# A change to a kernel

A Trainium2 kernel in Tile for eight cores. Each change is traced through the code before it is run; then its result is given, and at the end why.

## The inputs

From the reference program:

~~~python
D_MODEL = 1024
BATCH = 1
SEQ = 256
DEPTH = 2
GRID_W = 64
CTX_LEN = 256
D_FF = 2816
FFN_RES = 0.5
N_MOD = 9
EPS = 1e-6
CONV_CH = 512
CONV_GROUPS = 8
CONV_WIDTH = 31
NA_HEADS = 8
NA_HEAD_DIM = 64
NA_WIDTH = NA_HEADS * NA_HEAD_DIM
NA_WIN_R = 8
NA_WIN_C = 16
EVEN_IN = 2 * CONV_CH + 3 * NA_WIDTH
MIX_WIDTH = CONV_CH + NA_WIDTH
SC_WIDTH = D_MODEL
SC_CONV = 3
N_EVEN = (DEPTH + 1) // 2
N_ODD = DEPTH // 2
kernel_name = "hybrid_conformer_natten_shortconv_dit"
_first_inputs = setup_float32
_narrow_inputs = setup_float32
~~~

The reference program's inputs, by name, type and shape, before any split over the cores:

~~~text
x: bfloat16 [1, 256, 1024]
c: bfloat16 [1, 1024]
ctx: bfloat16 [1, 256, 1024]
c_ctx: bfloat16 [1024]
w_mod: bfloat16 [2, 1024, 9216]
b_mod: bfloat16 [2, 9216]
norm_g: bfloat16 [2, 6, 1024]
ff1_w_gu: bfloat16 [2, 1024, 5632]
ff1_w_down: bfloat16 [2, 2816, 1024]
ff2_w_gu: bfloat16 [2, 1024, 5632]
ff2_w_down: bfloat16 [2, 2816, 1024]
ev_w_in: bfloat16 [1, 1024, 2560]
ev_w_out: bfloat16 [1, 1024, 1024]
ev_dw_w: bfloat16 [1, 31, 512]
ev_dw_b: bfloat16 [1, 512]
ev_ln_g: bfloat16 [1, 512]
ev_ln_b: bfloat16 [1, 512]
ev_rpb: bfloat16 [1, 8, 15, 31]
od_w_in: bfloat16 [1, 1024, 3072]
od_conv_w: bfloat16 [1, 3, 1024]
od_w_out: bfloat16 [1, 1024, 1024]
~~~

## The kernel

This version passes the check below. Lines that stand in the diff are not repeated here, as marked.

~~~python
import numpy as np
import ml_dtypes
from concourse import mybir
import concourse.bass as bass
RG = [list(range(8))]
BF = mybir.dt.bfloat16
F32 = mybir.dt.float32
I32 = mybir.dt.int32
ALU = mybir.AluOpType
ACTF = mybir.ActivationFunctionType
AX = mybir.AxisListType
EPS = 1e-6
ALL8 = ("core_a", "core_b", "hbm")
MAGIC = 1597374464.0
C2, C1, C0 = 0.38859636, -1.278046, 1.88943646
RK1, RK2 = C1 / C2, C0 / C2
MS = (128, 128, 96)
def input_shard_spec():
    return {
        "ff1_w_down": (None, ALL8, None),
        "ff2_w_down": (None, ALL8, None),
        "ev_dw_w": (None, None, ALL8),
        "ev_dw_b": (None, ALL8),
        "ev_ln_g": (None, ALL8),
        "ev_ln_b": (None, ALL8),
        "ev_rpb": (None, ALL8, None, None),
        "od_conv_w": (None, None, ALL8),
        "od_w_out": (None, ALL8, None),
    }
def _consts():
    ident = np.eye(128, dtype=np.float32)
    anti = np.zeros((128, 128), np.float32)
    for q in range(128):
        anti[(q // 64) * 64 + 63 - (q % 64), q] = 1.0
    cen = np.tile(np.eye(64, dtype=np.float32) - 1.0 / 64.0, (2, 1))
    mask = np.zeros((128, 4, 64), np.float32)
    for p in range(128):
        w = 63 - (p % 64)
        cs = min(max(w - 8, 0), 64 - 16)
        for wk in range(64):
            if not (cs <= wk < cs + 16):
                mask[p, :, wk] = -1e30
    eps = np.zeros((128, 16), np.float32)
    tot = 1024.0 * EPS
    base = np.float32(np.float32(tot / 128).astype(ml_dtypes.bfloat16))
    eps[:, :] = base
# ... lines 47 to 53 stand in the diff
    from contextlib import ExitStack
    es = ExitStack()
    with es:
        pool = es.enter_context(tc.sbuf_pool(name="sb", bufs=1))
        rot = es.enter_context(tc.sbuf_pool(name="rot", bufs=2))
        pp = es.enter_context(tc.psum_pool(name="pp", bufs=1))
        dram = es.enter_context(tc.tile_pool(name="dr", bufs=1, space=bass.MemoryType.DRAM))
        pid = nc.sync.partition_id()
        def load(out, in_):
            return nc.sync.dma_start(out=out, in_=in_)
        def mm(out, lhsT, rhs, start, stop):
# ... lines 65 to 154 stand in the diff
        def rsqrt(src, n, parts=128, tag="rs"):
            y0 = rot.tile([128, n], I32, name=tag + "y0", tag=tag + "y0", bufs=1 if n > 16 else 2)
            nc.vector.tensor_scalar(y0[0:parts], src.bitcast(I32), -0.5, MAGIC, op0=ALU.mult, op1=ALU.add)
            yf = y0[0:parts].bitcast(F32)
            t = rot.tile([128, n], F32, name=tag + "t", tag=tag + "t", bufs=1 if n > 16 else 2)
            TT(t[0:parts], yf, yf, ALU.mult)
            TT(t[0:parts], t[0:parts], src, ALU.mult)
            nc.vector.scalar_tensor_tensor(t[0:parts], t[0:parts], RK1, t[0:parts], op0=ALU.add, op1=ALU.mult)
# ... lines 163 to 188 stand in the diff
        def svec(m1, g, nm):
            v = pool.tile([128, 8], F32, name=nm)
            nc.vector.scalar_tensor_tensor(v[:], m1, 1.0, g, op0=ALU.add, op1=ALU.mult)
            nc.vector.tensor_scalar(v[:], v[:], 32.0 * C2, None, op0=ALU.mult)
            return v
        def avec(m2, g, f, nm):
            v = pool.tile([128, 8], F32, name=nm)
# ... lines 196 to 201 stand in the diff
            junk = rot.tile([128, 1024], BF, name="junk", tag="big")
            for a in range(2):
                nc.scalar.activation(junk[:], t[:, a, :], ACTF.Square, accum_out=ss[:, a:a + 1])
            nc.vector.tensor_scalar(ss[:], ss[:], 1024.0 * EPS, None, op0=ALU.add)
            r = rsqrt(ss[:], 2, tag="rs0")
# ... lines 207 to 215 stand in the diff
                    nc.scalar.activation(h[:, k, :], ph[:], ACTF.Identity, bias=m0ev[:, 0, k, ci:ci + 1], scale=s0[:, k:k + 1])
# ... lines 217 to 223 stand in the diff
        for i, nm in enumerate(("x", "c")):
            for h in range(2):
                X[nm, h] = rot.tile([128, 8, 16], F32, name=f"X{nm}{h}", tag=f"X{nm}{h}")
                nc.vector.tensor_copy(X[nm, h][:], pso[:, :, i * 32 + h * 16:i * 32 + h * 16 + 16])
        def ffn(rhs, W, st):
            gu, dn = W
            hid = rot.tile([128, 3, 128], BF, name="hid", tag="hid", bufs=3)
            for i in range(3):
                M = MS[i]
                ps = pp.tile([128, 2, 128], F32, name="gups", tag="gu", bufs=3)
                for g in range(2):
                    for k in range(8):
                        mm(ps[0:M, g, :], gu[:, k, g * 352 + i * 128:g * 352 + i * 128 + M], rhs(k), k == 0, k == 7)
# ... lines 237 to 260 stand in the diff
            return r.unsqueeze(1).to_broadcast([128, 8, 16])
        def sumsq_rsqrt(sq):
            S = pp.tile([128, 16], F32, name="S", tag="S")
            mm(S[:], ones, epsr, True, False)
# ... lines 265 to 326 stand in the diff
        gsc = pool.tile([64, 1], F32, name="gsc")
        nc.vector.tensor_scalar(gsc[:], lnv[:, 1:2], C2, None, op0=ALU.mult)
        for t in range(2):
            nc.gpsimd.tensor_tensor(brev[t][:].rearrange("p r w -> p (r w)"), brev[t][:].rearrange("p r w -> p (r w)"), wmask, op=ALU.add)
        kk = pool.tile([64, 512], BF, name="kk")
        qq = pool.tile([64, 256], BF, name="qq")
        vv = pool.tile([128, 4, 64], BF, name="vv")
        xg = pool.tile([128, 288], BF, name="xg")
# ... lines 335 to 341 stand in the diff
                for g in range(2):
                    for k in range(8):
                        mm(ps[:, g, :], evw[:, k, 2 * g:2 * g + 2, :].rearrange("p a b -> p (a b)"), rhs(k), k == 0, k == 7)
                sgt = rot.tile([64, 128], F32, name="sgt", tag="sgt")
                nc.scalar.activation(sgt[:], ps[64:128, 0, :], ACTF.Tanh, scale=0.5)
                glu = rot.tile([64, 128], F32, name="glu", tag="glu")
                nc.vector.scalar_tensor_tensor(glu[:], sgt[:], 1.0, ps[0:64, 0, :], op0=ALU.add, op1=ALU.mult)
                nc.vector.tensor_scalar(xg[0:64, 15 + h * 128:143 + h * 128], glu[:], 0.5, None, op0=ALU.mult)
                lo = 0 if h else 1
                nc.vector.tensor_scalar(xg[64:128, h * 128 + lo - 1:h * 128 + 127], glu[:, lo:128], 0.5, None, op0=ALU.mult)
                nc.scalar.mul(qq[:, h * 128:(h + 1) * 128], ps[0:64, 1, :], 0.125)
                nc.vector.tensor_copy(kk[:, h * 128:(h + 1) * 128], ps[64:128, 1, :])
            else:
                for k in range(8):
# ... lines 356 to 362 stand in the diff
        ymix = pool.tile([128, 256], BF, name="ymix")
        for t in range(2):
            Sp = pp.tile([128, 512], F32, name="Sp", tag="gu", bufs=3)
            mm(Sp[:], qq[:, t * 128:(t + 1) * 128], kk[:], True, False)
            mm(Sp[:, 0:256], anti, brev[t][:].rearrange("p r w -> p (r w)"), False, True)
            nm_ = rot.tile([128, 1], F32, name="nmax", tag="nmax")
            nc.vector.tensor_reduce(nm_[:], Sp[:], axis=AX.X, op=ALU.max, negate=True)
            P = rot.tile([128, 512], BF, name="P", tag="P")
            den = rot.tile([128, 1], F32, name="den", tag="den")
            nc.scalar.activation(P[:], Sp[:], ACTF.Exp, bias=nm_[:], accum_out=den[:])
            rd = rot.tile([128, 1], F32, name="rd", tag="rd")
# ... lines 374 to 380 stand in the diff
            nc.vector.tensor_copy(pt[:], PT[:])
            yb = pp.tile([128, 128], F32, name="yb", tag="Y")
            for kt in range(4):
                mm(yb[64:128, :], vv[:, kt, :], pt[:, kt, :], kt == 0, kt == 3)
            nc.scalar.copy(ymix[64:128, t * 128:(t + 1) * 128], yb[64:128, :])
        cvp = pp.tile([64, 256], F32, name="cvp", tag="gu", bufs=3)
        for j in range(16):
            mm(cvp[:], cw[:, j, :], xg[:, j:j + 256], j == 0, j == 15)
        d2 = pool.tile([64, 256], BF, name="d2")
        nc.scalar.activation(d2[:], cvp[:], ACTF.Square, bias=cb[:])
        dd = pool.tile([64, 256], F32, name="dd")
        nc.vector.tensor_scalar(dd[:], cvp[:], cb[:], None, op0=ALU.add)
        vp = pp.tile([64, 256], F32, name="vp", tag="gu", bufs=3)
        mm(vp[:], o64[0:64, :], d2[:], True, True)
        vs = pool.tile([64, 256], F32, name="vs")
        nc.vector.tensor_scalar(vs[:], vp[:], EPS, None, op0=ALU.add)
# ... lines 397 to 471 stand in the diff
            nc.vector.tensor_copy(ot[:, 0:512], po[:, 0:512])
            nc.scalar.copy(ot[:, 512:1024], po[:, 512:1024])
            nc.sync.dma_start(out=outs[0][0, h * 128:(h + 1) * 128, :], in_=ot[:])
~~~

## The check

Each version is built for the chip and then run in the instruction-level simulator with its race detector on. The run must end, and the outputs must be finite and agree with the reference within bounds. A version can fail by a data race, a semaphore race, a deadlock, NaN or inf, wrong values, a read of memory that it has not written, or a refusal by the build. The simulator fills memory that was never written with NaN and refuses most reads of bytes that still belong to an earlier tile. Tile gives a tile its slot at its first write; tiles of one tag take their slots in the order in which the code first writes them, while other ready work may be reordered; a deadlock over slots is found when the kernel is built. The race detector takes semaphore waits and drains, with what follows from them, as order. Queue order serves between TensorE's matmuls and transposes, except in the row-tile case below; on another engine it does not order a compute instruction's write after an earlier compute instruction's read, whatever the distance. It also counts as data races, when nothing orders them, two engines on one PSUM bank and 32-partition quadrant, reads included; two matmuls from different row tiles of one tiling mode into one bank and quadrant; and two Pool instructions in which different Q7 cores both read or both write the same 16 partitions, the cores being counted from each operand's start partition. A wait on an engine's compute instruction covers its earlier compute instructions. Most reads of SBUF or PSUM bytes last written under another tensor's name are refused, padding included.

## Change 1, to the kernel above

~~~diff
--- before.py
+++ after.py
@@ -47,7 +47,7 @@
     eps[127, :] = tot - 127.0 * float(base)
     ones = np.ones((128, 128), np.float32)
     o64 = np.full((128, 64), 1.0 / 64.0, np.float32)
-    return np.concatenate([ident, anti, ones, mask.reshape(128, 256), cen, o64, eps], axis=1)
+    return np.concatenate([ident, ones, anti, mask.reshape(128, 256), cen, o64, eps], axis=1)
 def kernel(tc, ins, outs):
     nc = tc.nc
     x_in, ctx_in = ins["x"], ins["ctx"]
@@ -65,90 +65,115 @@
             nc.tensor.matmul(out, lhsT, rhs, start=start, stop=stop)
         def TT(out, a, b, op):
             nc.vector.tensor_tensor(out, a, b, op=op)
+        class Lazy:
+            def __init__(self, *a, **k):
+                self.a, self.t = (a, k), None
+            def __getitem__(self, i):
+                if self.t is None:
+                    self.t = rot.tile(*self.a[0], **self.a[1])
+                return self.t[i]
+        DEP = mybir.DependencyInfo(mybir.DependencyClass.Sync, mybir.DependencyReason.DATA)
+        todo = []
+        def pump(n, ev=None):
+            for _ in range(n):
+                if todo:
+                    ld = todo.pop(0)()
+                    if ev is not None:
+                        tc.add_manual_dep(ld.ins, ev.ins.name, DEP, reason="pace")
         cvals = _consts().astype(ml_dtypes.bfloat16)
         cdram = nc.inline_tensor(cvals, name="ctab")
         ctab = pool.tile([128, cvals.shape[1]], BF, name="ctab")
+        ctb2 = pool.tile([128, 256], BF, name="ctb2")
         cc_row = pool.tile([16, 128], BF, name="cc_row")
-        load(cc_row[0:8, :], ins["c"][0, :].rearrange("(t f) -> t f", t=8))
-        load(cc_row[8:16, :], ins["c_ctx"][:].rearrange("(t f) -> t f", t=8))
-        load(ctab[:], cdram[:, :])
+        nc.scalar.dma_start(out=cc_row[0:8, :], in_=ins["c"][0, :].rearrange("(t f) -> t f", t=8))
+        nc.scalar.dma_start(out=cc_row[8:16, :], in_=ins["c_ctx"][:].rearrange("(t f) -> t f", t=8))
+        load(ctb2[:], cdram[:, 0:256])
         o = 0
         def cut(n):
             nonlocal o
             a = ctab[:, o:o + n]
             o += n
             return a
-        ident, anti, ones, wmask, cen, o64, epsr = [cut(n) for n in (128, 128, 128, 256, 64, 64, 16)]
-        def wm_load(l, lo, n, nm):
-            t = rot.tile([128, 8, n], BF, name=nm, tag="wm0" if n == 256 else "wm", bufs=1)
+        _id, _on, anti, wmask, cen, o64, epsr = [cut(n) for n in (128, 128, 128, 256, 64, 64, 16)]
+        ident, ones = ctb2[:, 0:128], ctb2[:, 128:256]
+        def wm_tile(l, lo, n, nm):
+            t = Lazy([128, 8, n], BF, name=nm, tag="sh0" if n == 256 else "wm", bufs=1)
             b = pool.tile([1, n], BF, name=nm + "b")
-            load(t[:], ins["w_mod"][l, :, bass.ds(pid * n + lo, n)].rearrange("(k p) n -> p k n", p=128))
-            load(b[:], ins["b_mod"][l:l + 1, bass.ds(pid * n + lo, n)])
-            return t, b
-        wm0 = wm_load(0, 0, 256, "wm0")
+            src = ins["w_mod"][l].rearrange("(k p) n -> p k n", p=128)
+            def ld(ks):
+                return lambda: load(t[:, ks, :], src[:, ks, bass.ds(pid * n + lo, n)])
+            return (t, b), [lambda: load(b[:], ins["b_mod"][l:l + 1, bass.ds(pid * n + lo, n)])], ld
+        wm0, ldb, ld = wm_tile(0, 0, 256, "wm0")
+        ld(slice(0, 8))()
+        ldb[0]()
         xt = {}
+        tokt = Lazy([128, 2, 2, 1024], BF, name="tok", tag="sh1", bufs=1)
         for nm, src in (("x", x_in), ("c", ctx_in)):
-            t = pool.tile([128, 2, 1024], BF, name="tok_" + nm)
-            load(t[:], src[0, :, :].rearrange("(a p) n -> p a n", p=128))
+            t = tokt[:, len(xt)]
+            for a in range(2):
+                load(t[:, a, :], src[0, a * 128:(a + 1) * 128, :])
             xt[nm] = t
         gn = pool.tile([96, 128], BF, name="gn")
         load(gn[:], ins["norm_g"].rearrange("l j (t f) -> (l j t) f", f=128))
         def ffn_w(l, which):
-            gu = pool.tile([128, 8, 704], BF, name=f"gu{l}{which}")
+            gu = pool.tile([128, 8, 704], BF, name=f"gu{l}{which}") if (l, which) != (1, 2) else Lazy([128, 8, 704], BF, name="gu12", tag="sh1", bufs=1)
             dn = pool.tile([128, 3, 1024], BF, name=f"dn{l}{which}")
             src = ins[f"ff{which}_w_gu"][l].rearrange("(k p) n -> p k n", p=128)
-            for kh in range(2):
-                ks = slice(kh * 4, kh * 4 + 4)
-                load(gu[:, ks, 0:352], src[:, ks, bass.ds(pid * 352, 352)])
-                load(gu[:, ks, 352:704], src[:, ks, bass.ds(pid * 352 + 2816, 352)])
+            for g in range(2):
+                for kh in range(2):
+                    ks = slice(kh * 4, kh * 4 + 4)
+                    todo.append(lambda ks=ks, g=g: load(gu[:, ks, g * 352:g * 352 + 352], src[:, ks, bass.ds(pid * 352 + g * 2816, 352)]))
             dsrc = ins[f"ff{which}_w_down"][l]
-            load(dn[:, 0:2, :], dsrc[0:256, :].rearrange("(a p) n -> p a n", p=128))
-            load(dn[0:96, 2, :], dsrc[256:352, :])
+            todo.append(lambda: load(dn[:, 0:2, :], dsrc[0:256, :].rearrange("(a p) n -> p a n", p=128)))
+            todo.append(lambda: load(dn[0:96, 2, :], dsrc[256:352, :]))
             return gu, dn
         W01 = ffn_w(0, 1)
-        wm1 = wm_load(0, 2048, 896, "wm1")
+        wm1, ldb, ld = wm_tile(0, 2048, 896, "wm1")
+        todo += ldb + [ld(slice(2 * i, 2 * i + 2)) for i in range(4)]
         own = pool.tile([64, 1024], BF, name="own")
         for i, src in enumerate((x_in, ctx_in)):
             for h in range(2):
-                load(own[i * 32 + h * 16:i * 32 + h * 16 + 16, :], src[0, bass.ds(pid * 16 + h * 128, 16), :])
+                todo.append(lambda i=i, h=h, src=src: load(own[i * 32 + h * 16:i * 32 + h * 16 + 16, :], src[0, bass.ds(pid * 16 + h * 128, 16), :]))
+        todo.append(lambda: load(ctab[:], cdram[:, :]))
         evw = pool.tile([128, 8, 5, 64], BF, name="evw")
         esrc = ins["ev_w_in"][0].rearrange("(k p) n -> p k n", p=128)
         for j in range(5):
-            load(evw[:, :, j, :], esrc[:, :, bass.ds(pid * 64 + 512 * j, 64)])
+            todo.append(lambda j=j: load(evw[:, :, j, :], esrc[:, :, bass.ds(pid * 64 + 512 * j, 64)]))
         evo = pool.tile([128, 1024], BF, name="evo")
-        load(evo[0:64, :], ins["ev_w_out"][0, bass.ds(pid * 64, 64), :])
-        load(evo[64:128, :], ins["ev_w_out"][0, bass.ds(pid * 64 + 512, 64), :])
+        for j in range(2):
+            todo.append(lambda j=j: load(evo[64 * j:64 * j + 64, :], ins["ev_w_out"][0, bass.ds(pid * 64 + 512 * j, 64), :]))
         dww = pool.tile([16, 128], BF, name="dww")
         nc.gpsimd.memset(dww[:], 0.0)
-        load(dww[0:16, 0:64], ins["ev_dw_w"][0, 0:16, :])
-        load(dww[0:15, 64:128], ins["ev_dw_w"][0, 16:31, :])
+        todo.append(lambda: load(dww[0:16, 0:64], ins["ev_dw_w"][0, 0:16, :]))
+        todo.append(lambda: load(dww[0:15, 64:128], ins["ev_dw_w"][0, 16:31, :]))
         lnr = pool.tile([3, 64], BF, name="lnr")
-        load(lnr[0:1, :], ins["ev_dw_b"][:, :])
-        load(lnr[1:2, :], ins["ev_ln_g"][:, :])
-        load(lnr[2:3, :], ins["ev_ln_b"][:, :])
+        for i, nm in enumerate(("ev_dw_b", "ev_ln_g", "ev_ln_b")):
+            todo.append(lambda i=i, nm=nm: load(lnr[i:i + 1, :], ins[nm][:, :]))
         tp = pool.tile([15, 128], BF, name="tp")
         nc.gpsimd.memset(tp[:], 0.0)
-        load(tp[:, 48:79], ins["ev_rpb"][0, 0, :, :])
+        todo.append(lambda: load(tp[:, 48:79], ins["ev_rpb"][0, 0, :, :]))
         tpd = dram.tile([15, 128], BF, name="tpd")
-        load(tpd[:, :], tp[:])
+        todo.append(lambda: load(tpd[:, :], tp[:]))
         brev = [pool.tile([128, 4, 64], BF, name=f"brev{t}") for t in range(2)]
         for r in range(4):
             s = tpd[:, :]
             ap = bass.AP(s.tensor, s.offset + (7 - r) * 128, [[1, 64], [128, 4], [1, 64]])
-            load(brev[r // 2][(r % 2) * 64:(r % 2) * 64 + 64, :, :], ap)
+            todo.append(lambda r=r, ap=ap: load(brev[r // 2][(r % 2) * 64:(r % 2) * 64 + 64, :, :], ap))
+        n_early = len(todo)
         W02 = ffn_w(0, 2)
-        wm2 = wm_load(1, 0, 1152, "wm2")
+        wm2, ldb, ld = wm_tile(1, 0, 1152, "wm2")
+        todo += ldb + [ld(slice(i, i + 1)) for i in range(8)]
         W11 = ffn_w(1, 1)
-        odw = pool.tile([128, 8, 3, 128], BF, name="odw")
+        odw = Lazy([128, 8, 3, 128], BF, name="odw", tag="sh2", bufs=1)
         osrc = ins["od_w_in"][0].rearrange("(k p) n -> p k n", p=128)
         for j in range(3):
-            load(odw[:, :, j, :], osrc[:, :, bass.ds(pid * 128 + 1024 * j, 128)])
+            todo.append(lambda j=j: load(odw[:, :, j, :], osrc[:, :, bass.ds(pid * 128 + 1024 * j, 128)]))
         odo = pool.tile([128, 1024], BF, name="odo")
-        load(odo[:], ins["od_w_out"][0, :, :])
+        todo.append(lambda: load(odo[:], ins["od_w_out"][0, :, :]))
         ocw = pool.tile([3, 128], BF, name="ocw")
-        load(ocw[:], ins["od_conv_w"][0, :, :])
+        todo.append(lambda: load(ocw[:], ins["od_conv_w"][0, :, :]))
         W12 = ffn_w(1, 2)
-        ps = pp.tile([128, 16], BF, name="ps_c", tag="misc")
+        ps = pp.tile([128, 16], BF, name="ps_c", tag="Y")
         nc.tensor.transpose(ps[:], cc_row[:], ident[0:16, 0:16])
         sc = pool.tile([128, 2, 8], BF, name="sc")
         nc.scalar.activation(sc[:].rearrange("p c k -> p (c k)"), ps[:], ACTF.Silu)
@@ -163,26 +188,27 @@
             out = rot.tile([128, n], F32, name=tag + "o", tag=tag + "o", bufs=1 if n > 16 else 2)
             nc.vector.scalar_tensor_tensor(out[0:parts], t[0:parts], RK2, yf, op0=ALU.add, op1=ALU.mult)
             return out
-        def gather(out, in_, pattern, stream, kind):
+        def gather(out, in_, pattern, stream, kind, ev=None, n=0):
             with tc.collective(replica_groups=RG, shared_outs=[out], sems=1, stream=stream) as cc:
                 (recv,) = cc.sems
                 inc = cc.remote_dma_broadcast_einops(out, in_, remote_sem=recv, **{kind: pattern})
                 cc.wait_inc(recv, inc, acquire=[out])
-        def modvec(wm, n, nm, stream):
+            pump(n, ev)
+        def modvec(wm, n, nm, stream, npump=0):
             t, b = wm
             nch = n // 128
-            ps = pp.tile([128, nch, 2], F32, name="ps_" + nm, tag="misc")
+            ps = pp.tile([128, nch, 2], F32, name="ps_" + nm, tag="Y")
             for j in range(nch):
                 for k in range(8):
                     mm(ps[:, j, :], t[:, k, j * 128:(j + 1) * 128], sc[:, :, k], k == 0, False)
                 mm(ps[:, j, :], b[0:1, j * 128:(j + 1) * 128], ones[0:1, 0:2], False, True)
             s = pool.tile([128, nch, 2], F32, name="s_" + nm)
-            nc.vector.tensor_copy(s[:], ps[:])
+            evi = nc.vector.tensor_copy(s[:], ps[:])
             ev = pool.tile([128, 8, nch, 2], F32, name="e_" + nm)
-            gather(ev[:], s[:], "R p n c -> S p R n c", stream, "repeat")
+            gather(ev[:], s[:], "R p n c -> S p R n c", stream, "repeat", evi, npump)
             return ev[:].rearrange("p r n c -> p (r n) c").rearrange("p (k t) c -> p k t c", t=8)
-        m0ev = modvec(wm0, 256, "m0", "mod")
-        psg = pp.tile([128, 96], BF, name="ps_g", tag="misc")
+        m0ev = modvec(wm0, 256, "m0", "mod", n_early)
+        psg = pp.tile([128, 96], BF, name="ps_g", tag="Y")
         nc.tensor.transpose(psg[:], gn[:], ident[0:96, 0:96])
         gT = pool.tile([128, 12, 8], F32, name="gT")
         nc.vector.tensor_copy(gT[:].rearrange("p j t -> p (j t)"), psg[:])
@@ -196,6 +222,7 @@
             nc.vector.scalar_tensor_tensor(v[:], m2, 32.0 * C2 * f, g, op0=ALU.mult, op1=ALU.mult)
             return v
         hfirst = {}
+        h0t = Lazy([128, 2, 8, 256], BF, name="h0", tag="sh2", bufs=1)
         for ci, nm in enumerate(("x", "c")):
             t = xt[nm]
             ss = pool.tile([128, 2], F32, name="ss_" + nm)
@@ -207,9 +234,9 @@
             for a in range(2):
                 nc.vector.tensor_scalar(t[:, a, :], t[:, a, :], r[:, a:a + 1], None, op0=ALU.mult)
             s0 = svec(m0ev[:, 1, :, ci], gT[:, 0, :], "s0_" + nm)
-            h = pool.tile([128, 8, 256], BF, name="h0_" + nm)
+            h = h0t[:, ci]
             for k in range(8):
-                ph = pp.tile([128, 256], BF, name="ph", tag="dn", bufs=2)
+                ph = pp.tile([128, 256], BF, name="ph", tag="dn", bufs=3)
                 for a in range(2):
                     nc.tensor.transpose(ph[:, a * 128:(a + 1) * 128], t[:, a, k * 128:(k + 1) * 128], ident)
                 if k % 2:
@@ -217,7 +244,7 @@
                 else:
                     nc.vector.tensor_scalar(h[:, k, :], ph[:], s0[:, k:k + 1], m0ev[:, 0, k, ci:ci + 1], op0=ALU.mult, op1=ALU.add)
             hfirst[nm] = h
-        pso = pp.tile([128, 8, 64], BF, name="ps_own", tag="misc")
+        pso = pp.tile([128, 8, 64], BF, name="ps_own", tag="Y")
         for k in range(8):
             nc.tensor.transpose(pso[:, k, :], own[:, k * 128:(k + 1) * 128], ident[0:64, 0:64])
         X = {}
@@ -237,24 +264,26 @@
                 sg = rot.tile([128, 128], F32, name="sg", tag="sg", bufs=3)
                 nc.scalar.activation(sg[0:M], ps[0:M, 0, :], ACTF.Silu)
                 TT(hid[0:M, i, :], sg[0:M], ps[0:M, 1, :], ALU.mult)
-            return down(lambda i: hid[0:MS[i], i, :], lambda i, j: dn[0:MS[i], i, j * 128:(j + 1) * 128], 3, st)
-        def down(rhs, lhs, nk, st):
+            return down(lambda i: hid[0:MS[i], i, :], lambda i, j: dn[0:MS[i], i, j * 128:(j + 1) * 128], 3, st, 1)
+        def down(rhs, lhs, nk, st, n=0):
             snd = rot.tile([128, 8, 8, 16], BF, name="snd" + st, tag="snd" + st, bufs=2 if st in "AB" else 1)
-            for q in range(2):
-                ps = pp.tile([128, 4, 128], F32, name="dnps", tag="dn", bufs=2)
-                for j in range(4):
-                    for i in range(nk):
-                        mm(ps[:, j, :], lhs(i, q * 4 + j), rhs(i), i == 0, i == nk - 1)
-                o = snd[:, :, q * 4:(q + 1) * 4, :].rearrange("p d j t -> p j d t")
-                i_ = ps[:].rearrange("p j (d t) -> p j d t", t=16)
-                if q == 0:
-                    nc.scalar.copy(o, i_)
+            js = ((0, 1, 2), (3, 4, 5), (6, 7))
+            ps = [pp.tile([128, len(g), 128], F32, name="dnps", tag="dn", bufs=3) for g in js]
+            for part in ([list(range(nk - 1))] if nk > 1 else []) + [[nk - 1]]:
+                for g, p in zip(js, ps):
+                    for jj, j in enumerate(g):
+                        for i in part:
+                            mm(p[:, jj, :], lhs(i, j), rhs(i), i == 0 and (jj == 0 or nk == 1), i == nk - 1 and (jj == len(g) - 1 or nk == 1))
+            for gi, (g, p) in enumerate(zip(js, ps)):
+                o = snd[:, :, g[0]:g[-1] + 1, :].rearrange("p d j t -> p j d t")
+                i_ = p[:].rearrange("p j (d t) -> p j d t", t=16)
+                if gi % 2 == 0:
+                    evi = nc.scalar.copy(o, i_)
                 else:
-                    nc.vector.tensor_copy(o, i_)
+                    evi = nc.vector.tensor_copy(o, i_)
             rcv = rot.tile([128, 8, 128], BF, name="rcv" + st, tag="rcv" + st, bufs=2 if st in "AB" else 1)
-            gather(rcv[:], snd[:].rearrange("p d j t -> p d (j t)"), "R p S f -> S p R f", st, "rearrange")
+            gather(rcv[:], snd[:].rearrange("p d j t -> p d (j t)"), "R p S f -> S p R f", st, "rearrange", evi, n)
             return rcv
-        hvt = {}
         def bc_t(v):
             return v.unsqueeze(2).to_broadcast([128, 8, 16])
         def bc_k(r):
@@ -265,62 +294,125 @@
             for k in range(8):
                 mm(S[:], ones, sq[:, k, :], False, k == 7)
             return rsqrt(S[:], 16)
-        def post(rcv, key, a):
+        def newX(key):
+            return rot.tile([128, 8, 16], F32, name=f"X{key[0]}{key[1]}", tag=f"X{key[0]}{key[1]}")
+        def sumY(rcv):
             Y = pp.tile([128, 8, 16], F32, name="Y", tag="Y")
             for s in range(8):
                 mm(Y[:].rearrange("p k t -> p (k t)"), ident, rcv[:, s, :], s == 0, s == 7)
-            sq = rot.tile([128, 8, 16], BF, name="sq", tag="sq")
-            nc.scalar.activation(sq[:], Y[:], ACTF.Square)
-            Z = rot.tile([128, 8, 16], F32, name="Z", tag="Z")
+            return Y
+        def t16(nm, dt=F32):
+            return rot.tile([128, 8, 16], dt, name=nm, tag=nm)
+        def square(src):
+            sq = t16("sq", BF)
+            nc.scalar.activation(sq[:], src, ACTF.Square)
+            return sq
+        def post(rcv, key, a):
+            Y = sumY(rcv)
+            sq = square(Y[:])
+            Z = t16("Z")
             TT(Z[:], Y[:], bc_t(a[:]), ALU.mult)
             r = sumsq_rsqrt(sq)
             TT(Z[:], Z[:], bc_k(r[:]), ALU.mult)
-            Xn = rot.tile([128, 8, 16], F32, name=f"X{key[0]}{key[1]}", tag=f"X{key[0]}{key[1]}")
+            Xn = newX(key)
             TT(Xn[:], Z[:], X[key][:], ALU.add)
             X[key] = Xn
-        def pre(key, s, m0, st):
-            sq = rot.tile([128, 8, 16], BF, name="sq", tag="sq")
-            nc.scalar.activation(sq[:], X[key][:], ACTF.Square)
-            G = rot.tile([128, 8, 16], F32, name="G", tag="G")
+        def hv_tile(st):
+            return rot.tile([128, 8, 8, 16], BF, name="hv" + st, tag="hv" + st, bufs=2 if st in "AB" else 1)
+        def post_pre(rcv, key, a, s, m0, st, n=0):
+            post(rcv, key, a)
+            sq = square(X[key][:])
+            G = t16("G")
             TT(G[:], X[key][:], bc_t(s[:]), ALU.mult)
             r = sumsq_rsqrt(sq)
             TT(G[:], G[:], bc_k(r[:]), ALU.mult)
             hs = rot.tile([128, 8, 16], BF, name="hs" + st, tag="hs" + st)
-            TT(hs[:], G[:], bc_t(m0), ALU.add)
-            hv = rot.tile([128, 8, 8, 16], BF, name="hv" + st, tag="hv" + st, bufs=2 if st in "AB" else 1)
-            gather(hv[:].rearrange("p r k t -> p r (k t)"), hs[:].rearrange("p k t -> p (k t)"), "R p f -> S p R f", st, "repeat")
-            hvt[key] = hv
-            return lambda k: hv[:, :, k, :]
+            evi = nc.vector.tensor_tensor(hs[:], G[:], bc_t(m0), op=ALU.add)
+            hv = hv_tile(st)
+            gather(hv[:].rearrange("p r k t -> p r (k t)"), hs[:].rearrange("p k t -> p (k t)"), "R p f -> S p R f", st, "repeat", evi, n)
+            return hv
+        def post_send(rcv, key, a, s, sa, st, n=0):
+            Xs = t16("Xs")
+            TT(Xs[:], X[key][:], bc_t(s[:]), ALU.mult)
+            Y = sumY(rcv)
+            sq = square(Y[:])
+            Zs = t16("Zs")
+            TT(Zs[:], Y[:], bc_t(sa[:]), ALU.mult)
+            Z = t16("Z")
+            TT(Z[:], Y[:], bc_t(a[:]), ALU.mult)
+            r = sumsq_rsqrt(sq)
+            TT(Zs[:], Zs[:], bc_k(r[:]), ALU.mult)
+            hs = rot.tile([128, 8, 16], BF, name="hs" + st, tag="hs" + st)
+            evi = nc.vector.tensor_tensor(hs[:], Zs[:], Xs[:], op=ALU.add)
+            hv = hv_tile(st)
+            gather(hv[:].rearrange("p r k t -> p r (k t)"), hs[:].rearrange("p k t -> p (k t)"), "R p f -> S p R f", st, "repeat", evi, n)
+            TT(Z[:], Z[:], bc_k(r[:]), ALU.mult)
+            Xn = newX(key)
+            TT(Xn[:], Z[:], X[key][:], ALU.add)
+            X[key] = Xn
+            r2 = sumsq_rsqrt(square(Xn[:]))
+            rx = rot.tile([128, 8, 16], F32, name="rx" + st, tag="rx" + st)
+            gather(rx[:], r2[:], "R p f -> S p R f", "r" + st, "repeat")
+            return hv, rx[:].rearrange("p r t -> p (r t)")
+        def bias_cols(m0, lhs, ms, nm):
+            n = len(ms)
+            mb = pool.tile([128, 8], BF, name="mb_" + nm)
+            nc.vector.tensor_copy(mb[:], m0)
+            ps = pp.tile([128, n], F32, name="psb_" + nm, tag="S")
+            for i, M in enumerate(ms):
+                for k in range(8):
+                    mm(ps[0:M, i:i + 1], lhs(k, i), mb[:, k:k + 1], k == 0, k == 7)
+            out = pool.tile([128, n], F32, name="bc_" + nm)
+            for i, M in enumerate(ms):
+                nc.vector.tensor_copy(out[0:M, i:i + 1], ps[0:M, i:i + 1])
+            return out
+        def ffn_s(hv, rx, bias, W, st, n=0):
+            gu, dn = W
+            hid = rot.tile([128, 3, 128], BF, name="hid", tag="hid", bufs=3)
+            for i in range(3):
+                M = MS[i]
+                ps = pp.tile([128, 2, 128], F32, name="gups", tag="gu", bufs=3)
+                for g in range(2):
+                    for k in range(8):
+                        mm(ps[0:M, g, :], gu[:, k, g * 352 + i * 128:g * 352 + i * 128 + M], hv[:, :, k, :], k == 0, k == 7)
+                tg = rot.tile([128, 2, 128], F32, name="tg", tag="tg", bufs=2)
+                for g in range(2):
+                    TT(tg[0:M, g, :], ps[0:M, g, :], rx[0:M, :], ALU.mult)
+                sg = rot.tile([128, 128], F32, name="sg", tag="sg", bufs=3)
+                nc.scalar.activation(sg[0:M], tg[0:M, 0, :], ACTF.Silu, bias=bias[0:M, i:i + 1])
+                nc.vector.scalar_tensor_tensor(hid[0:M, i, :], tg[0:M, 1, :], bias[0:M, 3 + i:4 + i], sg[0:M], op0=ALU.add, op1=ALU.mult)
+            return down(lambda i: hid[0:MS[i], i, :], lambda i, j: dn[0:MS[i], i, j * 128:(j + 1) * 128], 3, st, n)
+        def ffn_bias(m0, W, nm):
+            return bias_cols(m0, lambda k, i: W[0][:, k, (i // 3) * 352 + (i % 3) * 128:(i // 3) * 352 + (i % 3) * 128 + MS[i % 3]], MS + MS, nm)
         ST = {("x", 0): "A", ("x", 1): "B", ("c", 0): "C", ("c", 1): "D"}
         LAT = [("x", 0), ("x", 1)]
         keys = LAT + [("c", 0), ("c", 1)]
+        hm = {}
         rcv = {}
+        m1ev = None
         for key in keys:
             h = hfirst[key[0]]
+            ci = 0 if key[0] == "x" else 1
             rcv[key] = ffn(lambda k, h=h, key=key: h[:, k, key[1] * 128:(key[1] + 1) * 128], W01, ST[key])
-            if key == ("x", 1):
+            if m1ev is None:
                 m1ev = modvec(wm1, 896, "m1", "mod")
-        a0 = {nm: avec(m1ev[:, 0, :, ci], gT[:, 1, :], 0.5, "a0" + nm) for ci, nm in enumerate("xc")}
-        s1 = {nm: svec(m1ev[:, 2, :, ci], gT[:, 2, :], "s1" + nm) for ci, nm in enumerate("xc")}
-        hm = {}
-        for key in keys:
-            ci = 0 if key[0] == "x" else 1
-            post(rcv[key], key, a0[key[0]])
-            hm[key] = pre(key, s1[key[0]], m1ev[:, 1, :, ci], ST[key])
-        psw = pp.tile([128, 16], BF, name="ps_w", tag="misc")
+                a0 = {nm: avec(m1ev[:, 0, :, ci], gT[:, 1, :], 0.5, "a0" + nm) for ci, nm in enumerate("xc")}
+                s1 = {nm: svec(m1ev[:, 2, :, ci], gT[:, 2, :], "s1" + nm) for ci, nm in enumerate("xc")}
+            hm[key] = post_pre(rcv[key], key, a0[key[0]], s1[key[0]], m1ev[:, 1, :, ci], ST[key], 1)
+        psw = pp.tile([128, 16], BF, name="ps_w", tag="Y")
         nc.tensor.transpose(psw[:], dww[:], ident[0:16, 0:16])
         wT = pool.tile([128, 16], F32, name="wT")
         nc.vector.tensor_copy(wT[:], psw[:])
         cw = pool.tile([128, 16, 64], BF, name="cw")
         for j in range(16):
             nc.gpsimd.tensor_scalar(cw[:, j, :], cen, wT[:, j:j + 1], None, op0=ALU.mult)
-        psl = pp.tile([64, 3], BF, name="ps_l", tag="misc")
+        psl = pp.tile([64, 3], BF, name="ps_l", tag="Y")
         nc.tensor.transpose(psl[:], lnr[:], ident[0:3, 0:3])
         lnb16 = pool.tile([64, 3], BF, name="lnb16")
         nc.vector.tensor_copy(lnb16[:], psl[:])
         lnv = pool.tile([64, 3], F32, name="lnv")
         nc.vector.tensor_copy(lnv[:], psl[:])
-        psb = pp.tile([64, 1], F32, name="ps_b", tag="misc")
+        psb = pp.tile([64, 1], F32, name="ps_b", tag="Y")
         mm(psb[:], cen[0:64, :], lnb16[:, 0:1], True, True)
         cb = pool.tile([64, 1], F32, name="cb")
         nc.vector.tensor_copy(cb[:], psb[:])
@@ -335,7 +427,8 @@
         nc.gpsimd.memset(xg[:], 0.0)
         for key in keys:
             h = key[1]
-            rhs = hm[key]
+            hv = hm[key]
+            rhs = lambda k, hv=hv: hv[:, :, k, :]
             lat = key[0] == "x"
             ps = pp.tile([128, 3, 128], F32, name="evps", tag="gu", bufs=3)
             if lat:
@@ -356,7 +449,7 @@
                     mm(ps[0:64, 1, :], evw[:, k, 3, :], rhs(k), k == 0, k == 7)
                 nc.vector.tensor_copy(kk[:, 256 + h * 128:256 + (h + 1) * 128], ps[0:64, 1, :])
             hc = rot.tile([128, 8, 8, 16], BF, name="hc", tag="big")
-            nc.vector.tensor_copy(hc[:].rearrange("p k r t -> p r k t"), hvt[key][:])
+            nc.vector.tensor_copy(hc[:].rearrange("p k r t -> p r k t"), hv[:])
             for k in range(8):
                 mm(ps[:, 2, 0:64], hc[:, k, :, :].rearrange("p r t -> p (r t)"), evw[:, k, 4, :], k == 0, k == 7)
             nc.scalar.copy(vv[:, (0 if lat else 2) + h, :], ps[:, 2, 0:64])
@@ -374,7 +467,7 @@
             nc.vector.reciprocal(rd[:], den[:])
             dg = rot.tile([128, 128], BF, name="dg", tag="dg")
             nc.vector.tensor_scalar(dg[:], ident, rd[:], None, op0=ALU.mult)
-            PT = pp.tile([128, 4, 128], F32, name="PT", tag="dn", bufs=2)
+            PT = pp.tile([128, 4, 128], F32, name="PT", tag="dn", bufs=3)
             for kt in range(4):
                 mm(PT[:, kt, :], P[:, kt * 128:(kt + 1) * 128], dg[:], True, True)
             pt = rot.tile([128, 4, 128], BF, name="pt", tag="pt")
@@ -397,75 +490,85 @@
         rv = rsqrt(vs[:], 256, parts=64, tag="rsc")
         TT(dd[:], dd[:], rv[0:64], ALU.mult)
         nc.scalar.activation(ymix[0:64, :], dd[:], ACTF.Silu, bias=lnv[:, 2:3], scale=gsc[:])
+        def mulvec(x, y, nm):
+            v = pool.tile([128, 8], F32, name=nm)
+            TT(v[:], x[:], y[:], ALU.mult)
+            return v
         a1 = avec(m1ev[:, 3, :, 0], gT[:, 3, :], 1.0, "a1")
         s2 = svec(m1ev[:, 5, :, 0], gT[:, 4, :], "s2")
+        sa1 = mulvec(a1, s2, "sa1")
         a2 = avec(m1ev[:, 6, :, 0], gT[:, 5, :], 0.5, "a2")
         for key in LAT:
             h = key[1]
-            rcv[key] = down(lambda i, h=h: ymix[:, h * 128:(h + 1) * 128], lambda i, j: evo[:, j * 128:(j + 1) * 128], 1, ST[key])
-        for key in LAT:
-            post(rcv[key], key, a1)
-            hm[key] = pre(key, s2, m1ev[:, 4, :, 0], ST[key])
-        m2ev = modvec(wm2, 1152, "m2", "mod")
-        L1 = {}
-        for k3 in range(3):
-            L1["s", k3] = svec(m2ev[:, 3 * k3 + 1, :, 0], gT[:, 6 + 2 * k3, :], f"ls{k3}")
-            L1["a", k3] = avec(m2ev[:, 3 * k3 + 2, :, 0], gT[:, 7 + 2 * k3, :], 1.0 if k3 == 1 else 0.5, f"la{k3}")
-        psc = pp.tile([128, 3], BF, name="ps_oc", tag="misc")
+            rcv[key] = down(lambda i, h=h: ymix[:, h * 128:(h + 1) * 128], lambda i, j: evo[:, j * 128:(j + 1) * 128], 1, ST[key], 1)
+            hm[key] = post_send(rcv[key], key, a1, s2, sa1, ST[key], 1)
+        b02 = ffn_bias(m1ev[:, 4, :, 0], W02, "f02")
+        psc = pp.tile([128, 3], BF, name="ps_oc", tag="Y")
         nc.tensor.transpose(psc[:], ocw[:], ident[0:3, 0:3])
         ocT = pool.tile([128, 3], F32, name="ocT")
         nc.vector.tensor_copy(ocT[:], psc[:])
         ocd = pool.tile([128, 3, 128], BF, name="ocd")
         for j in range(3):
             nc.gpsimd.tensor_scalar(ocd[:, j, :], ident, ocT[:, j:j + 1], None, op0=ALU.mult)
+        m2ev = None
+        L1 = {}
         for key in LAT:
-            rcv[key] = ffn(hm[key], W02, ST[key])
+            rcv[key] = ffn_s(*hm[key], b02, W02, ST[key], 1)
+            if m2ev is None:
+                m2ev = modvec(wm2, 1152, "m2", "mod")
+                for k3 in range(3):
+                    L1["s", k3] = svec(m2ev[:, 3 * k3 + 1, :, 0], gT[:, 6 + 2 * k3, :], f"ls{k3}")
+                    L1["a", k3] = avec(m2ev[:, 3 * k3 + 2, :, 0], gT[:, 7 + 2 * k3, :], 1.0 if k3 == 1 else 0.5, f"la{k3}")
+                sa2 = mulvec(a2, L1["s", 0], "sa2")
+                sa3 = mulvec(L1["a", 0], L1["s", 1], "sa3")
+                sa4 = mulvec(L1["a", 1], L1["s", 2], "sa4")
+            hm[key] = post_send(rcv[key], key, a2, L1["s", 0], sa2, ST[key], 2)
+        b11 = ffn_bias(m2ev[:, 0, :, 0], W11, "f11")
         for key in LAT:
-            post(rcv[key], key, a2)
-            hm[key] = pre(key, L1["s", 0], m2ev[:, 0, :, 0], ST[key])
-        for key in LAT:
-            rcv[key] = ffn(hm[key], W11, ST[key])
-        for key in LAT:
-            post(rcv[key], key, L1["a", 0])
-            hm[key] = pre(key, L1["s", 1], m2ev[:, 3, :, 0], ST[key])
+            rcv[key] = ffn_s(*hm[key], b11, W11, ST[key], 2)
+            hm[key] = post_send(rcv[key], key, L1["a", 0], L1["s", 1], sa3, ST[key], 2)
+        bo = bias_cols(m2ev[:, 3, :, 0], lambda k, i: odw[:, k, i, :], (128, 128, 128), "od")
         cx = pool.tile([128, 258], BF, name="cx")
         nc.gpsimd.memset(cx[:], 0.0)
         bg = pool.tile([128, 256], F32, name="bg")
         for key in LAT:
             h = key[1]
-            rhs = hm[key]
-            ps = pp.tile([128, 3, 128], F32, name="odps", tag="gu", bufs=3)
-            for g in (1, 2, 0):
+            hv, rx = hm[key]
+            ps = pp.tile([128, 2, 128], F32, name="odps", tag="gu", bufs=3)
+            ps2 = pp.tile([128, 128], F32, name="odps2", tag="gu", bufs=3)
+            for g, o in ((1, ps[:, 0, :]), (2, ps[:, 1, :]), (0, ps2[:])):
                 for k in range(8):
-                    mm(ps[:, g, :], odw[:, k, g, :], rhs(k), k == 0, k == 7)
+                    mm(o, odw[:, k, g, :], hv[:, :, k, :], k == 0, k == 7)
+            tg = rot.tile([128, 2, 128], F32, name="tg", tag="tg", bufs=2)
+            for g in range(2):
+                TT(tg[:, g, :], ps[:, g, :], rx, ALU.mult)
             cs = rot.tile([128, 128], F32, name="cs", tag="cs")
-            nc.scalar.copy(cs[:], ps[:, 1, :])
-            TT(cx[:, 1 + h * 128:129 + h * 128], cs[:], ps[:, 2, :], ALU.mult)
-            nc.scalar.copy(bg[:, h * 128:(h + 1) * 128], ps[:, 0, :])
+            nc.scalar.activation(cs[:], tg[:, 0, :], ACTF.Identity, bias=bo[:, 1:2])
+            nc.vector.scalar_tensor_tensor(cx[:, 1 + h * 128:129 + h * 128], tg[:, 1, :], bo[:, 2:3], cs[:], op0=ALU.add, op1=ALU.mult)
+            TT(bg[:, h * 128:(h + 1) * 128], ps2[:], rx, ALU.mult)
         ym2 = pool.tile([128, 256], BF, name="ym2")
         for h in range(2):
             cp = pp.tile([128, 128], F32, name="cp", tag="gu", bufs=3)
             for j in range(3):
                 mm(cp[:], ocd[:, j, :], cx[:, h * 128 + j:h * 128 + j + 128], j == 0, j == 2)
-            TT(ym2[:, h * 128:(h + 1) * 128], bg[:, h * 128:(h + 1) * 128], cp[:], ALU.mult)
+            nc.vector.scalar_tensor_tensor(ym2[:, h * 128:(h + 1) * 128], bg[:, h * 128:(h + 1) * 128], bo[:, 0:1], cp[:], op0=ALU.add, op1=ALU.mult)
             key = ("x", h)
-            rcv[key] = down(lambda i, h=h: ym2[:, h * 128:(h + 1) * 128], lambda i, j: odo[:, j * 128:(j + 1) * 128], 1, ST[key])
+            rcv[key] = down(lambda i, h=h: ym2[:, h * 128:(h + 1) * 128], lambda i, j: odo[:, j * 128:(j + 1) * 128], 1, ST[key], 2)
+            hm[key] = post_send(rcv[key], key, L1["a", 1], L1["s", 2], sa4, ST[key], 2)
+        pump(100)
+        b12 = ffn_bias(m2ev[:, 6, :, 0], W12, "f12")
         for key in LAT:
-            post(rcv[key], key, L1["a", 1])
-            hm[key] = pre(key, L1["s", 2], m2ev[:, 6, :, 0], ST[key])
-        for key in LAT:
-            rcv[key] = ffn(hm[key], W12, ST[key])
-        for key in LAT:
+            rcv[key] = ffn_s(*hm[key], b12, W12, ST[key])
             h = key[1]
             st = ST[key]
             post(rcv[key], key, L1["a", 2])
             fs = rot.tile([128, 8, 16], BF, name="hs" + st, tag="hs" + st)
             nc.vector.tensor_copy(fs[:], X[key][:])
-            fv = rot.tile([128, 8, 8, 16], BF, name="hv" + st, tag="hv" + st, bufs=2 if st in "AB" else 1)
+            fv = hv_tile(st)
             gather(fv[:].rearrange("p r k t -> p r (k t)"), fs[:].rearrange("p k t -> p (k t)"), "R p f -> S p R f", st, "repeat")
             fc = rot.tile([128, 8, 8, 16], BF, name="fc", tag="big")
             nc.vector.tensor_copy(fc[:].rearrange("p k r t -> p r k t"), fv[:])
-            po = pp.tile([128, 1024], BF, name="po", tag="dn", bufs=2)
+            po = pp.tile([128, 1024], BF, name="po", tag="dn", bufs=3)
             for k in range(8):
                 nc.tensor.transpose(po[:, k * 128:(k + 1) * 128], fc[:, k, :, :].rearrange("p r t -> p (r t)"), ident)
             ot = rot.tile([128, 1024], BF, name="ot", tag="big")
~~~

### Trace

1. The diff, hunk by hunk.
 - `_consts`: the order becomes ident, ones, anti.
 - Loads: class `Lazy`, list `todo`, `pump(n, ev)`. `ctb2` holds columns 0:256. `cc_row` moves to the ACT queue. Most weight loads become lambdas in `todo`. `wm0`, `tok`, `h0`, `odw` and `gu12` move to tags sh0, sh1 and sh2.
 - PSUM: tag "misc" becomes "Y"; "dn" goes from 2 to 3 slots.
 - `gather` and `modvec`: gain pump counts.
 - `down`: three PSUM tiles, split over parts of i, new start and stop flags.
 - `post_pre`, `post_send`, `bias_cols`, `ffn_s`: new paths with a separate gather of `rx`.
 - Main loops: reordered per key; `pump(100)` before `b12`.

2. Constants. `cut` walks `_id, _on, anti, wmask, cen, o64, epsr` in the new concatenation order, and `ctb2[:, 0:128]`, `[:, 128:256]` are ident and ones. These match. `ctab` is loaded by a `todo` entry; the first reader is `epsr` in `sumsq_rsqrt`, after the m0 gather. This closes if that gather pumps the entry.

3. Early queue count. W01 gives 4 gu loads and 2 dn loads, 6; wm1 1 + 4 = 5; own 4; ctab 1; evw 5; evo 2; dww 2; lnr 3; tp 1; tpd 1; brev 4. The sum is 34 = `n_early`. `m0ev = modvec(wm0, 256, "m0", "mod", n_early)` pumps all 34, so W01, wm1, own and ctab are written in the trace before their readers. The lambdas bind their loop values as defaults or through a per-call closure. This place closes.

4. PSUM banks. gu 3, dn 3, Y 1, S 1 make 8, the limit in the Trainium skill's PSUM page. `dnps` is at most 3·128·4 = 1536 bytes, and `po` is 2048 bytes. Both fit one bank.

5. Do the flags in `down` lose sums? For nk = 3 and tile (0,1,2): jj=0, i=0 has start and clears the bank's bits; jj=0, i=1 adds; jj=1, i=0 has no start, finds clear bits and overwrites; i=1 adds; likewise jj=2. The second part, i=2, adds everywhere without start. The Trainium skill's PSUM page gives this as a working idiom for groups on disjoint columns: `first_mm` only on the first matmul of the bank. For nk = 1 each column block is one complete matmul, and a later start clears only bits, not data. This closes.

6. `bias_cols`: each column i finishes its eight k steps before the next start, so clearing bits harms nothing. `ps[0:M, i:i+1]` reads only written partitions. The consumers in `ffn_s` use `bias[0:M]`, M = MS[i]. Legal and covered.

7. Late queue order, index from 0 after the 34: W02 at 0–5; wm2 bias at 6 and its eight slices at 7–14; W11 at 15–20; odw at 21–23; odo at 24; `todo.append(lambda: load(ocw[:], ins["od_conv_w"][0, :, :]))` at 25; W12 at 26–31.

8. Pops in trace order. In the `for key in keys` loop, `ffn` calls `down(..., 3, st, 1)`, one pop; `modvec(wm1, 896, "m1", "mod")` has npump 0; `post_pre(..., ST[key], 1)` makes one pop. Trip x0 pops 0 and 1, trip x1 pops 2 and 3, trip c0 pops 4 and 5, trip c1 pops 6 and 7. The wm2 slice at 7 is traced after wm1's reads, so the shared "wm" slot is taken in order.

9. The LAT loop with `evo`: `down(..., 1, ST[key], 1)` and `post_send(..., 1)` make 2 pops per key, 4 in all. Twelve entries, 0–11, are now popped. `b02` reads W02's gu, entries 0–3, which are written. That one holds.

10. The next statement is `nc.tensor.transpose(psc[:], ocw[:], ident[0:3, 0:3])`. Who writes `ocw` before it? Its only load is entry 25, and only 0–11 have been pumped. The pumps lie in `gather` and in the `pump(100)` far below; `pump` is a new name, so the unchanged left-out lines cannot call it. No load of `ocw` has been issued in the program. Tile derives dependencies from the traced order, so the later load becomes a write after this read. The transpose therefore reads a tile that nothing has written. This follows on every schedule.

11. Remaining places. `ffn_s` for x0 pops entry 12, then `modvec(wm2, 1152, ...)` reads all eight wm2 slices while slices 6 and 7 (entries 13, 14) are not loaded. `post_send` with 2 pops 13 and 14; x1 pops 15, 16 and 17. `b11` reads the whole of W11's gu, entries 15–18, with 18 missing; and `ffn_s` with W11 for x0 reads `dn`, entries 19 and 20, before its own pump. The W11 loop then pops 18–25, so `odw` is present for `bo`, and `odo` for its `down`. `pump(100)` supplies W12 before `b12`. The shortage is thus not confined to `ocw`.

12. `Lazy` tags: sh1 holds tok, then gu12, whose first write is at index 26, after tok's readers; sh2 holds h0, then odw, at 21, after `hfirst` is consumed. Both orders match the code, and no cycle appears.

13. Weighing. The certain fault is the transpose of `ocw` before any write, with the wm2 and W11 reads behind it in program order. No race or cycle is needed for any of them. Unwritten SBUF is NaN in the simulator, so NaN would also follow. The forecast is a refused read of unwritten memory, met at `ocw` or, if other work is reordered, at wm2.

Verdict before the run: it reads memory that it has not written, or goes out of bounds (chance of passing: 4 in 100).

### Result

The version produced NaN or inf.

~~~text
concourse.bass_interp.WorkerFailure: Worker process crashed during simulation: 1 (exit code 1), 2 (exit code 1), 3 (exit code 1), 4 (exit code 1), 5 (exit code 1), 7 (exit code 1), 8 (exit code 1)
Worker 1 raised bass_rust.NonfiniteError: ps_oc_1567 has 384 nan elements, 100%
(The other workers' errors are in this exception's `raised`, and on stderr.)
~~~

## Trying a fix

Step 10 found this fault. `ps_oc` is the PSUM tile of the `ocw` transpose, `[128, 3]`, so its 384 elements at 100% nan are the whole output of an unloaded `ocw`. The short pumps of step 11 are the same slip, and are mended too.

~~~diff
--- before.py
+++ after.py
@@ -160,4 +160,6 @@
             ap = bass.AP(s.tensor, s.offset + (7 - r) * 128, [[1, 64], [128, 4], [1, 64]])
             todo.append(lambda r=r, ap=ap: load(brev[r // 2][(r % 2) * 64:(r % 2) * 64 + 64, :, :], ap))
+        ocw = pool.tile([3, 128], BF, name="ocw")
+        todo.append(lambda: load(ocw[:], ins["od_conv_w"][0, :, :]))
         n_early = len(todo)
         W02 = ffn_w(0, 2)
@@ -171,6 +173,4 @@
         odo = pool.tile([128, 1024], BF, name="odo")
         todo.append(lambda: load(odo[:], ins["od_w_out"][0, :, :]))
-        ocw = pool.tile([3, 128], BF, name="ocw")
-        todo.append(lambda: load(ocw[:], ins["od_conv_w"][0, :, :]))
         W12 = ffn_w(1, 2)
         ps = pp.tile([128, 16], BF, name="ps_c", tag="Y")
@@ -502,5 +502,5 @@
             h = key[1]
             rcv[key] = down(lambda i, h=h: ymix[:, h * 128:(h + 1) * 128], lambda i, j: evo[:, j * 128:(j + 1) * 128], 1, ST[key], 1)
-            hm[key] = post_send(rcv[key], key, a1, s2, sa1, ST[key], 1)
+            hm[key] = post_send(rcv[key], key, a1, s2, sa1, ST[key], 2)
         b02 = ffn_bias(m1ev[:, 4, :, 0], W02, "f02")
         psc = pp.tile([128, 3], BF, name="ps_oc", tag="Y")
@@ -514,5 +514,5 @@
         L1 = {}
         for key in LAT:
-            rcv[key] = ffn_s(*hm[key], b02, W02, ST[key], 1)
+            rcv[key] = ffn_s(*hm[key], b02, W02, ST[key], 2)
             if m2ev is None:
                 m2ev = modvec(wm2, 1152, "m2", "mod")
~~~

`n_early` becomes 35 and covers `ocw`. Late entries 0 to 15 are popped before the wm2 `modvec`, which needs 0 to 14; 0 to 21 before `b11` and W11's `down`, which need up to 20; 0 to 29 before `bo`. No tile is added, and sh1 and sh2 are still taken after their old readers. The risk is a second fault behind the NaN, in the new `rx` gathers or the bias algebra; both look consistent. Chance of passing: 85 in 100.

The patched version passed the check.

The run confirms that the four hunks together cure the fault, since each load is now issued before its reader; it was not run on a chip. No run tested the two larger pump counts alone. The pacing stays, but one more pop per call brings later loads forward, and the counts are still kept by hand. Issuing the outstanding entries just before `modvec(wm2, ...)` and `b11` would mend those two places too.

## Why change 1 failed

A tile's load has to be traced before its first read, because Tile takes dependencies from the traced order; the lambdas of `todo` are traced only when popped. Before the change the direct `load(ocw[:], ...)` in the setup gave this order.

On a chip this harms too: the code issues the load after the read, so `ocT` and the `ocd` taps come from whatever the SBUF held, and the output is wrong (not run).

The trace in hindsight. The cause was reached: step 10 decides it, on the counts of steps 3, 7, 8 and 9, which hold.

False in step 13: "The forecast is a refused read of unwritten memory". The run gave a NonfiniteError on the transpose's result.

False in step 11: "`pump(100)` supplies W12 before `b12`". The two `od` trips pop up to 4 each, so entries 26–31 are gone before `pump(100)`, which finds an empty list.

Step 11 also named a second fault: `wm2` slices 6 and 7 (entries 13 and 14), and `W11` entries 18–20, read too early. The patched version has neither, since its larger pump counts issue them first. No run shows these faults by themselves.

To carry over. When direct loads become a queue drained by counted pops, number the entries and count the pops issued before each tile's first read, including small tiles queued late.
